# A change to a kernel

A Trainium2 kernel in raw Bass. Each change is traced through the code before it is run; then its result is given, and at the end why.

## The inputs

From the reference program:

~~~python
D_MODEL = 1024
BATCH = 1
SEQ = 512
DEPTH = 1
N_META = 16
BLOCK = 128
PAD = BLOCK - N_META
HEAD_DIM = 64
N_HEADS_A = 8
N_KV_A = 2
GROUP_A = N_HEADS_A // N_KV_A
WINDOW = 128
N_HEADS_B = 8
T5_BUCKETS = 32
T5_MAX_DIST = 128
PEER_HEADS = 8
PEER_NKEYS = 128
PEER_EXPERTS = PEER_NKEYS * PEER_NKEYS
PEER_DQ = 256
PEER_TOPK = 16
PEER_CHUNK = 128
LN_EPS = 1e-5
NEG = -1e30
DEEPNORM_ALPHA = (2 * DEPTH) ** 0.25
DEEPNORM_BETA = (8 * DEPTH) ** -0.25
FORGET_BIAS = 3.0
W_QA = N_HEADS_A * HEAD_DIM
W_KA = N_KV_A * HEAD_DIM
W_B = N_HEADS_B * HEAD_DIM
IN_SIZES = (W_QA, W_KA, W_KA, W_B, W_B, W_B, N_HEADS_B, D_MODEL, D_MODEL)
IN_VALUE_COLS = (False, False, True, False, False, True, False, False, False)
IN_COLS = W_QA + 2 * W_KA + 3 * W_B + N_HEADS_B + 2 * D_MODEL
kernel_name = 'hybrid_swa_fox_peer_block'
_drawn_inputs = setup_inputs
def setup_inputs(seed: int = 0) -> dict:
    key = jax.random.key(seed)
    ks = jax.random.split(key, 24)
    f32 = jnp.float32
    D = D_MODEL
    beta = DEEPNORM_BETA
    nrm = lambda k, shape, s: jax.random.normal(k, shape, f32) * s
    x = nrm(ks[0], (BATCH, SEQ, D), 1.0)
    meta_tokens = nrm(ks[1], (N_META, D), 1.0)
    emb_ln_g = 1.0 + nrm(ks[2], (D,), 0.02)
    emb_ln_b = nrm(ks[3], (D,), 0.02)
    rel_bias = nrm(ks[4], (T5_BUCKETS, N_HEADS_A), 0.5)
    in_keys = jax.random.split(ks[5], len(IN_SIZES))
    w_in = jnp.concatenate(
        [nrm(kk, (DEPTH, D, n), D ** -0.5 * (beta if isv else 1.0))
         for kk, n, isv in zip(in_keys, IN_SIZES, IN_VALUE_COLS)], axis=-1)
    b_in = nrm(ks[6], (DEPTH, IN_COLS), 0.02)
    f0 = W_QA + 2 * W_KA + 3 * W_B
    b_in = b_in.at[:, f0:f0 + N_HEADS_B].add(FORGET_BIAS)
    attn_sinks = nrm(ks[7], (DEPTH, N_HEADS_A), 0.5)
    w_pa = nrm(ks[8], (DEPTH, W_QA, D), W_QA ** -0.5 * beta)
    w_pb = nrm(ks[9], (DEPTH, W_B, D), W_B ** -0.5 * beta)
    w_o = nrm(ks[10], (DEPTH, D, D), D ** -0.5 * beta)
    ln1_g = 1.0 + nrm(ks[11], (DEPTH, D), 0.02)
    ln1_b = nrm(ks[12], (DEPTH, D), 0.02)
    peer_wq = nrm(ks[13], (DEPTH, D, PEER_HEADS * PEER_DQ), D ** -0.5)
    peer_subkeys = nrm(ks[14], (DEPTH, PEER_HEADS, 2, PEER_NKEYS, PEER_DQ // 2), (PEER_DQ // 2) ** -0.5)
    peer_u = nrm(ks[15], (DEPTH, PEER_EXPERTS, D), D ** -0.5 * beta)
    peer_v = nrm(ks[16], (DEPTH, PEER_EXPERTS, D), beta)
    ln2_g = 1.0 + nrm(ks[17], (DEPTH, D), 0.02)
    ln2_b = nrm(ks[18], (DEPTH, D), 0.02)
    return {'x': x, 'meta_tokens': meta_tokens, 'emb_ln_g': emb_ln_g, 'emb_ln_b': emb_ln_b,
            'rel_bias': rel_bias, 'w_in': w_in, 'b_in': b_in, 'attn_sinks': attn_sinks,
            'w_pa': w_pa, 'w_pb': w_pb, 'w_o': w_o, 'ln1_g': ln1_g, 'ln1_b': ln1_b,
            'peer_wq': peer_wq, 'peer_subkeys': peer_subkeys, 'peer_u': peer_u, 'peer_v': peer_v,
            'ln2_g': ln2_g, 'ln2_b': ln2_b}
def setup_inputs(seed=0):
    import zlib
    import numpy as np
    out = dict(_drawn_inputs(seed))
    spreads = {}
    factors = {'meta_tokens': 21.143,
     'rel_bias': 3.852,
     'attn_sinks': 64.0,
     'ln2_g': 8.243,
     'ln2_b': 8.334}
    for name, (base, spread) in spreads.items():
        noise = np.random.default_rng([zlib.crc32(name.encode()), seed]).standard_normal(out[name].shape)
        drawn = base * np.exp(spread * noise) if base else spread * noise
        out[name] = __import__('jax').numpy.asarray(drawn.astype(out[name].dtype))
    for name, factor in factors.items():
        out[name] = (out[name] * factor).astype(out[name].dtype)
    return out
~~~

## The kernel

This version passes the check below. Parts that the changes do not touch are left out, as marked.

~~~python
from contextlib import ExitStack
import numpy as np
import concourse.bass as bass
from concourse import mybir
P = 128
D = 1024
SEQ = 512
META = 16
COLS = SEQ + META
HALF = COLS // 2
KT = D // P
NBLK = SEQ // P
HEADS = 8
HD = 64
NKEYS = 128
TOPK = 16
# ... lines 17 to 22 left out
RING = 4
N_PROJ = 19
# ... lines 25 to 28 left out
FIRST_MERGE = N_PROJ
N_GATE = 2 * (KT - 1)
# ... lines 31 to 35 left out
UNITS = 2 * NBLK * HEADS
# ... lines 37 to 41 left out
CHUNK = 8
BATCHES = DENSE // CHUNK
STORED = 16
STORES = DENSE // STORED
STORE_PARTS = 4
VGROUP = 8
GATHERS = 7
SLOTS = HEADS * TOPK
# ... lines 50 to 58 left out
SEARCHES = sorted([(FIRST_PQ + 4 + 2 * h, FIRST_PQ + 5 + 2 * h, 0, h) for h in range(HEADS)] +
# ... lines 60 to 73 left out
COEF = 16
def items_per_step():
    vector = [1.16] * (2 * NKEYS)
    for first, second in zip(UNIT_FIRST, UNIT_SECOND):
# ... lines 78 to 81 left out
    for at in DECODE:
# ... lines 83 to 85 left out
    for at in BATCH_AT:
        vector[at] += 2.55 if at > TURN[-1] else 1.85
        tensor[at + 3] += 0.95
    for s in range(NKEYS - AHEAD, 2 * NKEYS - AHEAD):
        vector[s] += 1.02
    for at in TURN[1:]:
        vector[at + 1] += 0.7
    share = 0.98
    while True:
        counts, room = [0] * (2 * NKEYS), 0.0
        for s in range(9, 2 * NKEYS - 4):
            room += share * tensor[s] - vector[s]
            most = 1 if NKEYS - 22 <= s < NKEYS + 6 else 2
            while room > 0 and counts[s] < most and sum(counts) < len(ITEMS):
                counts[s] += 1
                room -= 1.22 if ITEMS[sum(counts) - 1][0] == DOT else 1.29
            room = min(room, 1.2)
        if sum(counts) == len(ITEMS):
# ... lines 104 to 118 left out
class Chain:
    def __init__(self, eng, sem):
        self.eng, self.sem, self.n, self.past = eng, sem, 0, 0
    def mark(self, ins):
        ins.then_inc(self.sem, 1)
        self.n += 1
    def settle(self):
        self.eng.wait_ge(self.sem, self.n + self.past)
# ... lines 127 to 129 left out
    def link(self, ins):
        self.mark(ins)
        self.settle()
    def loop(self, i, each):
        self.start, self.each, self.past = self.n, each, i * each
    def end(self, times):
        assert self.n - self.start == self.each, (self.n - self.start, self.each)
        self.n = self.start + self.each * times
        self.past = 0
# ... lines 139 to 146 stand in the diff
        return [(0, META, None), (META, P, 0)] if n == 0 else [(0, P, n - 1), (P, P, n)]
    return [(0, META, None)] + [(META + P * b, P, b) for b in range(n + 1)]
def width_of(u):
    c, k, _ = pieces_of(u)[-1]
    return c + k
PAIRED = UNITS // 2
STEPS = [(u, u + 1) for u in range(0, PAIRED, 2)] + [(u,) for u in range(PAIRED, UNITS)]
N_STEPS = len(STEPS)
def placed(s):
    return [(u, i * width_of(u)) for i, u in enumerate(STEPS[s])]
def pieces_at(s):
    return [(u, first + c, keys, b) for u, first in placed(s) for c, keys, b in pieces_of(u)]
def has_meta(s):
    return sum(b is None for _, _, _, b in pieces_at(s))
TILES = [4] * 14 + [3] * 2 + [2] * 16 + [2, 2, 2, 2, 1, 1, 0, 0] + [0, 0, 0, 0, 2, 2, 2, 2]
def tiles_before(s):
    return sum(TILES[:s])
# ... lines 164 to 169 stand in the diff
          w_pq, subkeys, u_exp, v_exp, u_rows, norm_rows, out):
    ctx = ExitStack()
    with ctx:
        def sem(name):
            return ctx.enter_context(nc.semaphore(name))
        def place(stack, **specs):
            return [stack.enter_context(nc.sbuf_tensor(n, s, t)) for n, (s, t) in specs.items()]
        cst, ncol, bcol = place(ctx, cst=([P, C_COLS], F32), ncol=([P, 4 * KT], F32), bcol=([P, N_PROJ + 16], F32))
        raw, hi, lo = place(ctx, raw=([P, RING, D], F32), hi=([P, RING, D], F32R), lo=([P, RING, D], F32R))
        with ExitStack() as s:
            tok, gain_shift = place(s, tok=([P, NBLK, D], F32), gain_shift=([P, 2, D], F32))
        hT_hi, hT_lo = place(ctx, hT_hi=([P, KT, COLS], F32R), hT_lo=([P, KT, COLS], F32R))
# ... lines 182 to 186 left out
        one = cst[:, C_ONE:C_ONE + 1]
        spare, = place(ctx, spare=([P, 1], F32))
        with ExitStack() as s:
            biasA, qaT = place(s, biasA=([P, HEADS, 2 * P], F32), qaT=([P, 4, SEQ], F32))
        with ExitStack() as s:
            late_gates, = place(s, late_gates=([P, N_GATE // 2, SEQ], F32))
        acc, = place(ctx, acc=([P, KT, SEQ], F32))
        with ExitStack() as s:
            xin, xT = place(s, xin=([P, 5, D], F32), xT=([P, 2, COLS], F32))
            stats, mv, rs = place(s, stats=([P, 5, 12], F32), mv=([P, 5, 2], F32), rs=([P, 4, 5], F32))
        with ExitStack() as s:
            vT, logf = place(s, vT=([P, 5, COLS], F32), logf=([HEADS, 6, COLS], F32))
        with ExitStack() as s:
            oT_hi, oT_lo = place(s, oT_hi=([P, 2, 4, SEQ], F32R), oT_lo=([P, 2, 4, SEQ], F32R))
            with ExitStack() as t:
# ... lines 202 to 208 stand in the diff
                    relb, buck, wrow = place(v, relb=([BUCKETS, HEADS], F32), buck=([BUCKETS, 3 * P], F32),
                                             wrow=([HEADS, 2, 3 * P], F32))
                early_gates, = place(t, early_gates=([P, N_GATE // 2, SEQ], F32))
            gate, mix = place(s, gate=([P, 2, 2, SEQ], F32), mix=([P, 2, 2, SEQ], F32))
            m_hi, m_lo = place(s, m_hi=([P, KT, SEQ], F32R), m_lo=([P, KT, SEQ], F32R))
        with ExitStack() as s:
            diag, unit_h = place(s, diag=([P, 2 * NBLK, P], F32), unit_h=([P, 2, SEQ], F32))
            stats1, mv1, rs1 = place(s, stats1=([P, NBLK, 24], F32), mv1=([P, NBLK, 2], F32), rs1=([P, 5, NBLK], F32))
        with ExitStack() as s:
# ... lines 218 to 246 left out
            with ExitStack() as t:
                act_t, act_hi, act_lo = place(t, act_t=([P, RING, DENSE], F32), act_hi=([P, RING, DENSE], F32R),
                                              act_lo=([P, RING, DENSE], F32R))
                gate_even, _, gate_odd = place(t, gate_even=([P, STORES, VGROUP * STORED], F32),
# ... lines 251 to 255 left out
        psS = ctx.enter_context(nc.psum_tensor("psS", [P, 2, 2 * SEQ], F32))
        psT = ctx.enter_context(nc.psum_tensor("psT", [P, 2 * SEQ], F32))
        psO = ctx.enter_context(nc.psum_tensor("psO", [P, 2, SEQ], F32))
        banks = [psS[:, 0, 0:SEQ], psS[:, 0, SEQ:], psS[:, 1, 0:SEQ], psS[:, 1, SEQ:],
                 psT[:, 0:SEQ], psT[:, SEQ:], psO[:, 0, :], psO[:, 1, :]]
# ... lines 261 to 264 left out
        wide = [psS[:, 0, :], psS[:, 1, :], psT[:, :], psO[:, :, :].rearrange("p o q -> p (o q)")]
        w_dram = nc.dram_tensor("w_dram", [P, HEADS, 3 * P], F32).ap()
        c_dram = nc.dram_tensor("c_dram", [HEADS, COLS], F32).ap()
# ... lines 268 to 270 left out
        idx_dram = nc.dram_tensor("idx_dram", [EXTRA, SLOTS], U32).ap()
        g_dram = nc.dram_tensor("g_dram", [EXTRA, SLOTS], F32).ap()
        v_rows = v_exp.rearrange("b a d -> (b a) d")
        cst_in, bias_in, x_in, keys_in = sem("cst_in"), sem("bias_in"), [sem(f"x_in{t}") for t in range(5)], sem("keys_in")
        landed = [sem(f"landed{r}") for r in range(RING)]
        hi_done, lo_done, slab_used = sem("hi_done"), sem("lo_done"), sem("slab_used")
        std_done, norm_done, turned, xT_done, hT_hi_done, hT_lo_done = (
            sem("std_done"), sem("norm_done"), sem("turned"), sem("xT_done"), sem("hT_hi_done"), sem("hT_lo_done"))
        evacuated = sem("evacuated")
        z_done, soft_done, c_done, c_out, ck_in, c_turned = (
# ... lines 281 to 288 stand in the diff
        r_done, h_done = sem("r_done"), sem("h_done")
        r_turned, r_stats_done, var1_done, std1_done = sem("r_turned"), sem("r_stats_done"), sem("var1_done"), sem("std1_done")
        rs1_done, diag_done, shift_done, spread_done, unit_done = (
            sem("rs1_done"), sem("diag_done"), sem("shift_done"), sem("spread_done"), sem("unit_done"))
        ones_set = sem("ones_set")
        sk_hi_done, sk_done, pq_hi_done, pq_lo_done, sc_mm, sc_done = (
            sem("sk_hi_done"), sem("sk_done"), sem("pq_hi_done"), sem("pq_lo_done"), sem("sc_mm"), sem("sc_done"))
        gelu_done, now_used, decoded = sem("gelu_done"), sem("now_used"), sem("decoded")
        sc_out, now_in = [sem(f"sc_out{r}") for r in range(2)], [sem(f"now_in{r}") for r in range(2)]
        gelu_out = [sem(f"gelu_out{r}") for r in range(RING)]
        less_done, g_exp_done, g_done, idx_turned, gT_hi_done, idx_done = (
            sem("less_done"), sem("g_exp_done"), sem("g_done"), sem("idx_turned"), sem("gT_hi_done"), sem("idx_done"))
        hotAB_done, hot_done, hot_lo_done = sem("hotAB_done"), sem("hot_done"), sem("hot_lo_done")
        G_mm, G_act = sem("G_mm"), sem("G_act")
        more_out, more_idx_in, more_g_in = sem("more_out"), sem("more_idx_in"), sem("more_g_in")
        repeated = sem("repeated")
        gates_out = [sem(f"gates_out{r}") for r in range(2)]
        gel_in_s, gate_in_s = [sem(f"gel_in{r}") for r in range(RING)], [sem(f"gate_in{r}") for r in range(2)]
        act_done, ahi_done, alo_done = sem("act_done"), sem("ahi_done"), sem("alo_done")
        row_turned, row_done = sem("row_turned"), sem("row_done")
        gat_in, item_done, coef_done = [sem(f"gat_in{r}") for r in range(GATHERS)], sem("item_done"), sem("coef_done")
        v_mm, y_added = sem("v_mm"), sem("y_added")
        out_turned, tok_done, out_sent = sem("out_turned"), sem("tok_done"), sem("out_sent")
        rows_in, var2_done, std2_done = sem("rows_in"), sem("var2_done"), sem("std2_done")
        act_step, dve_step = sem("act_step"), sem("dve_step")
# ... lines 314 to 316 left out
        stores_of = [sum(staging(q) == r for q in range(STORES)) for r in range(2)]
        def slab_source(n):
            if n < FIRST_MERGE:
                return w_proj[n]
            if n < FIRST_OUT:
                return w_merge[n - FIRST_MERGE]
# ... lines 323 to 329 left out
        def load(sp, n):
            if n >= RING:
                sp.wait_ge(lo_done, n - RING + 1)
            sp.dma_start(raw[:, n % RING, :], slab_source(n)).then_inc(landed[n % RING], 16)
        def split_hi(act, n):
            act.wait_ge(landed[n % RING], 16 * (n // RING + 1))
            if n >= RING:
                act.wait_ge(slab_used, n - RING + 1)
            nc.scalar.activation(hi[:, n % RING, :], raw[:, n % RING, :], ACT.Copy).then_inc(hi_done, 1)
        def split_lo(dve, n):
            dve.wait_ge(hi_done, n + 1)
            nc.vector.tensor_tensor(lo[:, n % RING, :], raw[:, n % RING, :], hi[:, n % RING, :].bitcast(F32),
                                    ALU.subtract).then_inc(lo_done, 1)
# ... lines 343 to 350 left out
        def gate_bank(v):
            return psS[:, v % 2, SEQ:] if v < N_GATE - 1 else psO[:, 0, :]
        def gate_input(v):
            half = N_GATE // 2
            return early_gates[:, v, :] if v < half else late_gates[:, v - half, :]
        def exp_count(s):
            return sum(2 if unit_of(u)[0] else 1 for step in STEPS[:s + 1] for u in step)
# ... lines 358 to 360 left out
        def _(sp):
            for t in range(NBLK):
                sp.dma_start(xin[:, t, :], x[t * P:(t + 1) * P, :]).then_inc(x_in[t], 16)
            sp.dma_start(xin[0:META, NBLK, :], meta).then_inc(x_in[NBLK], 16)
            sp.dma_start(cst[:, :], consts).then_inc(cst_in, 16)
            sp.dma_start(ncol[:, :], norm_cols).then_inc(cst_in, 16)
            sp.dma_start(bcol[:, :], b_cols).then_inc(cst_in, 16)
            for n in range(RING):
                load(sp, n)
            sp.dma_start(relb[:, :], rel_bias).then_inc(bias_in, 16)
            sp.dma_start(buck[:, :], buckets).then_inc(bias_in, 16)
            sp.dma_start(wrow[:, 1, :], outside).then_inc(bias_in, 16)
            sp.dma_start(snk[:, 0, :], sinks.partition_broadcast(P)).then_inc(bias_in, 16)
            for n in range(RING, LAST):
                load(sp, n)
                for k in range(NBLK * HEADS):
                    if UNIT_FIRST[k] + 5 == n:
                        _, _, t, h = SEARCHES[k]
# ... lines 379 to 398 left out
                if v == 20:
                    sp.wait_ge(slab_used, FIRST_V)
# ... lines 401 to 407 left out
        def _(pool):
# ... lines 409 to 415 left out
            pool.dma_start(c_dram[:, 0:META], logf[:, 5, SEQ:COLS]).then_inc(c_out, 16)
            pool.dma_start(c_dram[:, META:COLS], logf[:, 5, 0:SEQ]).then_inc(c_out, 16)
# ... lines 418 to 437 left out
        def _(act):
# ... lines 439 to 443 left out
            for k in range(KT):
# ... lines 445 to 447 left out
                nc.scalar.activation(xT[:, k % 2, :], psS[:, k % 2, 0:COLS], ACT.Identity, scale=ncol[:, k:k + 1],
                                     bias=ncol[:, KT + k:KT + k + 1]).then_inc(xT_done, 1)
                act.wait_ge(xT_done, k + 1)
                nc.scalar.activation(hT_hi[:, k, :], xT[:, k % 2, :], ACT.Copy).then_inc(hT_hi_done, 1)
# ... lines 452 to 458 left out
            for b in range(NBLK + 1):
                act.wait_ge(v_turned, b + 1)
                if b < NBLK:
                    nc.scalar.activation(vN[:, b, :], psS[:, b % 2, 0:640], ACT.Copy).then_inc(v_ready, 1)
                else:
                    nc.scalar.activation(vM[:, :], psT[0:META, 0:640], ACT.Copy).then_inc(v_ready, 1)
            for s in range(N_STEPS + 4):
                if s < N_STEPS:
                    act.wait_ge(nmax_done, s + 1)
                    if s >= 2:
                        act.wait_ge(p_turned, s - 1)
                    for u, first in placed(s):
                        window, n, h, tile, half = unit_of(u)
                        if window:
                            nc.scalar.activation(sexp[:, u:u + 1], snk[:, 0, h:h + 1], ACT.Exp,
                                                 bias=nmax[:, u:u + 1]).then_inc(exp_done, 1)
                        cols = slice(first, first + width_of(u))
                        nc.scalar.activation(pexp[:, s % 2, cols], psS[:, s % 2, cols], ACT.Exp,
                                             bias=nmax[:, u:u + 1], accum_out=rsum[:, 0, u:u + 1]).then_inc(exp_done, 1)
                v = slab_ended(s - 1)
                if v is not None:
                    act.wait_ge(slab_used, FIRST_MERGE + v + 1)
                    tile = N_PROJ + 8 * (v % 2) + v // 2
                    nc.scalar.activation(gate_input(v), gate_bank(v), ACT.Identity,
# ... lines 483 to 496 stand in the diff
                w = block_ended(s - 3)
                if w is not None:
                    act.wait_ge(pv_mm, s - 2)
                    nc.scalar.activation(oT_hi[:, w // NBLK, :, (w % NBLK) * P:(w % NBLK + 1) * P],
                                         psO[:, w % 2, :].rearrange("p (t q) -> p t q", t=4),
                                         ACT.Copy).then_inc(o_hi_done, 1)
            for j in range(2):
                split_hi(act, FIRST_MERGE + N_GATE + j + AHEAD)
            for m in range(KT):
# ... lines 506 to 508 left out
                for j in range(2):
                    if m < KT - 1:
                        nc.scalar.activation(gate[:, m % 2, j, :], gate_input(2 * m + j), ACT.Sigmoid).then_inc(gate_done, 1)
                    else:
                        act.wait_ge(slab_used, FIRST_MERGE + N_GATE + j + 1)
                        nc.scalar.activation(gate[:, m % 2, j, :], psS[:, 1, j * SEQ:(j + 1) * SEQ], ACT.Sigmoid,
                                             bias=bcol[:, N_PROJ + 8 * j + m:N_PROJ + 8 * j + m + 1]).then_inc(gate_done, 1)
                act.wait_ge(mix_done, m + 1)
                nc.scalar.activation(m_hi[:, m, :], mix[:, m % 2, 0, :], ACT.Copy).then_inc(m_hi_done, 1)
# ... lines 518 to 522 left out
            for t in range(NBLK):
                nc.scalar.activation(diag[:, NBLK + t, :], ident, ACT.Copy, scale=rs1[:, 4, t:t + 1]).then_inc(shift_done, 1)
# ... lines 525 to 532 left out
            nc.scalar.activation(sk_hi[:, :, :], sk_raw[:, :, :], ACT.Copy).then_inc(sk_hi_done, 1)
            for q in range(N_PQ + 1):
                if q < N_PQ:
                    n = FIRST_PQ + q
                    split_hi(act, n + AHEAD)
                    act.wait_ge(slab_used, n + 1)
                    if q >= 2:
                        act.wait_ge(sc_mm, q - 1)
                    nc.scalar.activation(pq_hi[:, q % 2, :], pq_bank(q), ACT.Copy).then_inc(pq_hi_done, 1)
                if q >= 1:
# ... lines 543 to 545 left out
                    nc.scalar.activation(sc[:, (q - 1) % 2, :], banks[4 + (q - 1) % 4], ACT.Copy).then_inc(sc_done, 1)
# ... lines 547 to 549 left out
            def rows_of_first_block():
# ... lines 551 to 553 left out
                nc.scalar.activation(y_row[:, :], wide[2], ACT.Copy, scale=ALPHA).then_inc(row_done, 1)
# ... lines 555 to 570 left out
            def hot_low_parts(b):
                r, at = b % 2, b * CHUNK % P
# ... lines 573 to 588 left out
            def gelu_of_dots(c):
                act.wait_ge(item_done, DOTS_DONE[COEF * (c + 1) - 1])
                cols = slice(COEF * c, COEF * (c + 1))
                nc.scalar.activation(coef[:, cols], dots[:, cols], ACT.Gelu).then_inc(coef_done, 1)
            def norm_of_row_std(cols):
                nc.scalar.activation(rs2[:, 0, cols], mv2[:, cols, 1], ACT.Sqrt, bias=eps).then_inc(std2_done, 1)
            split_hi(act, FIRST_U + AHEAD)
            act.wait_ge(h_done, KT)
            nc.scalar.activation(y_more[:, :].rearrange("p (k t s) -> p k t s", k=KT, s=PARTS),
                                 acc[:, :, SEQ - EXTRA:SEQ].unsqueeze(3).to_broadcast([P, KT, EXTRA, PARTS]),
                                 ACT.Copy).then_inc(repeated, 1)
            evacuated_batches = stored_parts = gelu_chunks = 0
            for s in range(2 * NKEYS):
                v = s - NKEYS
                if v + AHEAD >= 0 and v + AHEAD < NKEYS:
                    w = v + AHEAD
                    act.wait_ge(act_done, w + 1)
                    if w >= RING:
                        act.wait_ge(slab_used, FIRST_V + w - RING + 1)
                    nc.scalar.activation(act_hi[:, w % RING, :], act_t[:, w % RING, :], ACT.Copy).then_inc(ahi_done, 1)
                if s < NKEYS:
                    act.wait_ge(slab_used, FIRST_U + s + 1)
# ... lines 611 to 622 left out
                if s in TURN:
                    act.wait_ge(idx_turned, TURN.index(s))
                    nc.scalar.activation(gT_hi[:, :], banks[5][:, 0:P], ACT.Copy, scale=GATE_SCALE).then_inc(gT_hi_done, 1)
# ... lines 626 to 646 left out
        def _(dve):
# ... lines 648 to 655 left out
            for t in range(NBLK + 1):
                rows = P if t < NBLK else META
# ... lines 658 to 669 left out
            for t in range(NBLK + 1):
                rows = P if t < NBLK else META
# ... lines 672 to 681 left out
            for n in range(N_PROJ):
                split_lo(dve, n + AHEAD)
                dve.wait_ge(slab_used, n + 1)
# ... lines 685 to 695 left out
                if 1 <= n <= 4 or 7 <= n <= 10:
                    dst = (qaT[:, n - 1, :] if n <= 4 else qbT[:, n - 7, :])
                    V.tensor_scalar(dst, square, bias, HD ** -0.5, ALU.add, ALU.mult).then_inc(evacuated, 1)
                else:
                    dst = kaT[:, :] if n == 5 else vT[:, 0, :] if n == 6 else (
# ... lines 701 to 706 left out
                    else:
                        V.tensor_scalar(halves(dst), ps, bias, None, ALU.add).then_inc(evacuated, 1)
                if n == 3:
# ... lines 710 to 715 left out
                    V.tensor_tensor_scan(logf[:, 5, 0:SEQ], logf[:, 1, 0:SEQ], logf[:, 4, 0:SEQ],
                                         logf[:, 5, COLS - 1:COLS], ALU.mult, ALU.add).then_inc(c_done, 1)
                if n == N_EARLY + 2:
                    dve.wait_ge(bias_in, 64)
                    dve.wait_ge(w_mm, 1)
                    V.tensor_tensor(wrow[:, 0, :], psO[0:HEADS, 0, 0:3 * P], wrow[:, 1, :], ALU.add).then_inc(w_done, 1)
# ... lines 722 to 727 left out
            for s in range(N_STEPS + 5):
                last_step = 1 <= s <= N_STEPS
                if last_step:
                    u0, u1 = STEPS[s - 1][0], STEPS[s - 1][-1] + 1
                def sum_done():
                    if last_step:
                        dve.wait_ge(exp_done, exp_count(s - 1))
# ... lines 735 to 740 left out
                if s < N_STEPS:
                    u, count = STEPS[s][0], len(STEPS[s])
                    window, n, h, tile, half = unit_of(u)
                    L = width_of(u)
                    S = psS[:, s % 2, 0:count * L].rearrange("p (g k) -> p g k", g=count)
                    dve.wait_ge(s_mm, s + 1)
                    if window:
# ... lines 748 to 753 left out
                        V.tensor_tensor(nmax[:, u:u + count], nmax[:, u:u + count], snk[:, 1, h:h + count],
                                        ALU.min).then_inc(nmax_done, 1)
                    else:
# ... lines 757 to 765 left out
                        V.tensor_reduce(nmax[:, u:u + count], S, AX.X, ALU.max, negate=True).then_inc(nmax_done, 1)
# ... lines 767 to 771 left out
                if last_step:
# ... lines 773 to 775 left out
                    ins.then_inc(p_done, 1)
# ... lines 777 to 780 left out
                if w is not None:
                    dve.wait_ge(o_hi_done, w + 1)
                    cols = slice((w % NBLK) * P, (w % NBLK + 1) * P)
                    V.tensor_tensor(oT_lo[:, w // NBLK, :, cols], psO[:, w % 2, :].rearrange("p (t q) -> p t q", t=4),
                                    oT_hi[:, w // NBLK, :, cols].bitcast(F32), ALU.subtract).then_inc(o_lo_done, 1)
            for j in range(2):
                split_lo(dve, FIRST_MERGE + N_GATE + j + AHEAD)
            for m in range(KT):
                split_lo(dve, FIRST_MIX + m + AHEAD)
                dve.wait_ge(slab_used, FIRST_MIX + m + 1)
# ... lines 791 to 808 left out
            for m in range(KT):
# ... lines 810 to 814 left out
                dve.wait_ge(slab_used, FIRST_OUT + m + 1)
# ... lines 816 to 843 left out
            def top_first(k):
                _, _, t, h = SEARCHES[k]
                r = k % 2
                cols = slice(h * TOPK, (h + 1) * TOPK)
                first, second = slice(h * TOPK, h * TOPK + 8), slice(h * TOPK + 8, (h + 1) * TOPK)
# ... lines 849 to 874 left out
            def top_second(k):
                _, _, t, h = SEARCHES[k]
                first, second = slice(h * TOPK, h * TOPK + 8), slice(h * TOPK + 8, (h + 1) * TOPK)
# ... lines 878 to 930 left out
            def gate_weights(t):
# ... lines 932 to 935 left out
                dst = g_row[:, 0:SLOTS] if t == 0 else best[:, t % 2, :]
# ... lines 937 to 958 left out
            def hot(b):
# ... lines 960 to 962 left out
                first = b * CHUNK % P
# ... lines 964 to 975 left out
            def weights_of_dots(c):
# ... lines 977 to 979 left out
                cols = slice(COEF * c, COEF * (c + 1))
                own.mark(V.tensor_tensor(coef[:, cols], coef[:, cols], g_row[:, cols], ALU.mult))
            def item(i):
# ... lines 983 to 999 left out
                if j > 0:
                    dve.wait_ge(item_done, max(a + 1 for a, it in enumerate(ITEMS) if it == (AXPY, j - 1)))
# ... lines 1002 to 1022 left out
            for s in range(2 * NKEYS):
# ... lines 1024 to 1026 left out
                if 0 <= v + AHEAD < NKEYS:
# ... lines 1028 to 1038 left out
                    at = w % VGROUP * STORED
                    V.tensor_tensor(act_t[:, w % RING, :].rearrange("p (q t) -> p q t", t=STORED),
                                    gel_in[:, w % RING, :].rearrange("p (q t) -> p q t", t=STORED),
                                    gate_in[g % 2][:, :, at:at + STORED], ALU.mult).then_inc(act_done, 1)
                if 0 <= v + 2 < NKEYS:
                    w = v + 2
                    dve.wait_ge(ahi_done, w + 1)
                    if w >= RING:
                        dve.wait_ge(slab_used, FIRST_V + w - RING + 1)
# ... lines 1048 to 1070 left out
            def row_var(cols):
                own.settle()
                V.tensor_copy(rs2[:, 1, cols], mv2[:, cols, 1]).then_inc(var2_done, 1)
# ... lines 1074 to 1115 left out
        def _(pe):
            mm, turn = nc.tensor.matmul, nc.tensor.transpose
            def slab(n, slot, out_ap, x_h, x_l, ks, ends=(True, True)):
                for a, (k, kx) in enumerate(ks):
                    wh, wl = slab_parts(slot, k)
                    last = split_product(out_ap, wh, wl, x_h(kx), x_l(kx), ends[0] and a == 0,
                                         ends[1] and a == len(ks) - 1)
                return last
            def tokens(k):
                return hT_hi[:, k, 0:SEQ]
            def tokens_lo(k):
# ... lines 1127 to 1129 left out
            for k in range(KT + 1):
                if k < KT:
# ... lines 1132 to 1139 left out
                    turn(psS[:, k % 2, SEQ:COLS], xin[0:META, NBLK, k * P:(k + 1) * P],
                         ident[0:META, 0:META]).then_inc(turned, 1)
                if k >= 1:
                    j = k - 1
                    if j == 0:
                        pe.wait_ge(lo_done, N_EARLY)
                    pe.wait_ge(hT_lo_done, k)
                    for n in range(N_EARLY):
                        halves = [slice(0, HALF), slice(HALF, COLS)] if n == 0 else [slice(0, SEQ)]
                        for b, cols in enumerate(halves):
                            out_ap = banks[4 + b][:, 0:HALF] if n == 0 else banks[5 + n]
                            last = slab(n, n, out_ap, lambda k: hT_hi[:, k, cols], lambda k: hT_lo[:, k, cols],
                                        [(j, j)], ends=(j == 0, j == KT - 1))
                        if j == KT - 1:
                            last.then_inc(slab_used, 1)
            pe.wait_ge(xT_done, KT)
            for n in range(N_EARLY, N_PROJ):
                pe.wait_ge(lo_done, n + 1)
                if n >= N_EARLY + 2:
                    pe.wait_ge(evacuated, n - 1)
                if n == N_EARLY + 2:
                    pe.wait_ge(bias_in, 64)
                    mm(psO[0:HEADS, 0, 0:3 * P], relb[:, :], buck[:, :], start=True, stop=True).then_inc(w_mm, 1)
                if 1 <= n <= 4 or 7 <= n <= 10:
                    last = slab(n, n % RING, psS[:, n % 2, 0:SEQ], tokens, tokens_lo, all_k)
                else:
                    for b in range(2):
                        half = slice(b * HALF, (b + 1) * HALF)
                        last = slab(n, n % RING, psS[:, n % 2, b * SEQ:b * SEQ + HALF], lambda k: hT_hi[:, k, half],
                                    lambda k: hT_lo[:, k, half], all_k)
                last.then_inc(slab_used, 1)
                if n == 6:
                    pe.wait_ge(c_done, 1)
                    for b in range(NBLK):
                        last = turn(psO[:, 1, b * HEADS:(b + 1) * HEADS], logf[:, 5, b * P:(b + 1) * P],
# ... lines 1175 to 1177 left out
            for b in range(NBLK + 1):
                if 2 <= b < NBLK:
                    pe.wait_ge(v_ready, b - 1)
                for f in range(5):
                    if b < NBLK:
                        last = turn(psS[:, b % 2, f * P:(f + 1) * P], vT[:, f, b * P:(b + 1) * P], ident)
                    else:
                        last = turn(psT[0:META, f * P:(f + 1) * P], vT[:, f, SEQ:COLS], ident)
                last.then_inc(v_turned, 1)
            pe.wait_ge(v_ready, NBLK + 1)
            def key_runs(u):
                runs = []
                for c, width, b in pieces_of(u):
                    k = 0 if b is None else META + b * P
                    if runs and runs[-1][2] == k:
                        runs[-1] = (*runs[-1][:2], k + width)
                    else:
                        runs.append((c, k, k + width))
                c, k0, k1 = runs[-1]
# ... lines 1197 to 1230 stand in the diff
                        pe.wait_ge(pT_done, s - 1)
                        pe.wait_ge(pM_done, max(1, meta_count(s - 2)))
                    at = at_meta = 0
                    for _, c, width, b in pieces_at(s - 1):
                        src = pexp[:, (s - 1) % 2, c:c + width]
                        if b is None:
                            last = turn(psT[0:META, SEQ + at_meta:SEQ + at_meta + P], src, ident)
                            at_meta += P
                        else:
                            last = turn(psT[:, at:at + P], src, ident)
                            at += P
                    last.then_inc(p_turned, 1)
# ... lines 1243 to 1267 stand in the diff
                slab(n, n % RING, psS[:, 1, j * SEQ:(j + 1) * SEQ], tokens, tokens_lo, all_k).then_inc(slab_used, 1)
            pe.wait_ge(o_lo_done, 2 * NBLK)
            for m in range(KT):
                n = FIRST_MIX + m
                pe.wait_ge(lo_done, n + 1)
                if m == 1:
                    pe.wait_ge(gate_in_done, N_GATE)
                if m >= 2:
                    pe.wait_ge(mix_done, m - 1)
                for e in range(2):
                    last = slab(n, n % RING, banks[4 + 2 * (m % 2) + e], lambda k: oT_hi[:, e, k, :],
                                lambda k: oT_lo[:, e, k, :], [(4 * e + k, k) for k in range(4)])
                last.then_inc(slab_used, 1)
            pe.wait_ge(ones_set, 1)
            def turn_sum(k):
# ... lines 1283 to 1285 left out
                for t in range(NBLK):
                    at = (t % 2 * 2 + k % 2) * P
                    last = turn(sum_bank(k // 2, t)[:, at:at + P], acc[:, k, t * P:(t + 1) * P], ident)
# ... lines 1289 to 1291 left out
            for m in range(N_OUT):
                n = FIRST_OUT + m
                pe.wait_ge(lo_done, n + 1)
                if m >= 2:
                    pe.wait_ge(r_done, m - 1)
                for k in range(KT):
                    if m == 0:
                        pe.wait_ge(m_lo_done, k + 1)
                    last = slab(n, n % RING, psS[:, m % 2, 0:SEQ], lambda k: m_hi[:, k, :], lambda k: m_lo[:, k, :],
                                [(k, k)], ends=(k == 0, k == KT - 1))
                last.then_inc(slab_used, 1)
# ... lines 1303 to 1305 left out
            for part, (done, bank) in enumerate(((diag_done, 1), (shift_done, 3))):
                pe.wait_ge(done, NBLK)
                for t in range(NBLK):
                    last = mm(banks[bank][:, t * P:(t + 1) * P], ones[:, :], diag[:, part * NBLK + t, :],
                              start=True, stop=True)
                last.then_inc(spread_done, 1)
            for q in range(3):
                pe.wait_ge(lo_done, FIRST_PQ + q + 1)
            for k in range(KT):
                pe.wait_ge(hT_lo_done, KT + k + 1)
                for q in range(3):
                    n = FIRST_PQ + q
                    last = slab(n, n % RING, pq_bank(q), tokens, tokens_lo, [(k, k)], ends=(k == 0, k == KT - 1))
                    if k == KT - 1:
                        last.then_inc(slab_used, 1)
            for q in range(3, N_PQ + 1):
                if q < N_PQ:
                    n = FIRST_PQ + q
                    pe.wait_ge(lo_done, n + 1)
                    if q >= 4:
                        pe.wait_ge(pq_lo_done, q - 1 if q >= 6 else q - 3)
                    slab(n, n % RING, pq_bank(q), tokens, tokens_lo, all_k).then_inc(slab_used, 1)
# ... lines 1328 to 1341 left out
            def gate_matrices(b):
# ... lines 1343 to 1347 left out
                for c in range(CHUNK):
                    dst = banks[4 + 2 * r + c // 4][:, (c % 4) * P:(c % 4 + 1) * P]
# ... lines 1350 to 1363 left out
            for s in range(NKEYS):
                n = FIRST_U + s
                pe.wait_ge(lo_done, n + 1)
                if s >= RING:
                    pe.wait_ge(gelu_done, s - RING + 1)
                slab(n, n % RING, banks[s % RING][:, 0:DENSE], dense, dense_lo, all_k).then_inc(slab_used, 1)
# ... lines 1370 to 1397 left out
            for v in range(NKEYS - 2):
                pe.wait_ge(lo_done, FIRST_V + v + 1)
# ... lines 1400 to 1402 left out
                last.then_inc(slab_used, 1)
            pe.wait_ge(lo_done, LAST)
# ... lines 1405 to 1440 left out
def kernel(x, meta_tokens, emb_ln_g, emb_ln_b, rel_bias, w_in, b_in, attn_sinks, w_pa, w_pb, w_o,
# ... lines 1442 to 1444 left out
    a = {k: np.asarray(v) for k, v in dict(
        x=x, meta=meta_tokens, eg=emb_ln_g, eb=emb_ln_b, rel=rel_bias, w_in=w_in, b_in=b_in, sinks=attn_sinks, w_pa=w_pa,
        w_pb=w_pb, w_o=w_o, g1=ln1_g, b1=ln1_b, wq=peer_wq, sk=peer_subkeys, u=peer_u, v=peer_v, g2=ln2_g,
        b2=ln2_b).items()}
    order = [h + 4 * s for h in range(4) for s in range(2)]
# ... lines 1450 to 1454 left out
    pick = np.concatenate([np.arange(fb, fb + P)] + [np.arange(qa + h * HD, qa + (h + 1) * HD) for h in order] +
                          [np.arange(ka, ka + 2 * P), np.arange(qb, fb)])
    w_proj = tiles(win[:, pick])
    both = np.stack([tiles(win[:, ga:ga + D]), tiles(win[:, gb:gb + D]),
                     np.concatenate([tiles(a["w_pa"][0].reshape(HEADS, HD, D)[order].reshape(512, D)),
                                     tiles(a["w_pb"][0])], axis=2)], axis=1)
    w_merge = np.concatenate([both[:, :2].reshape(2 * KT, P, D), both[:, 2].reshape(KT, P, D)])
    bias = a["b_in"][0]
    b_cols = np.concatenate([bias[pick], bias[ga:ga + 2 * D]]).reshape(-1, P).T
    norm_cols = np.stack([a[n].reshape(KT, P) for n in ("eg", "eb", "g1", "b1")]).reshape(-1, P).T
# ... lines 1465 to 1471 stand in the diff
        "u_exp": a["u"][0].reshape(NKEYS, NKEYS, KT, P).transpose(1, 3, 2, 0).reshape(NKEYS, P, D),
        "v_exp": a["v"][0].reshape(NKEYS, NKEYS, D).transpose(1, 0, 2),
        "u_rows": a["u"][0].reshape(NKEYS, NKEYS, D).transpose(1, 0, 2).reshape(NKEYS * NKEYS, D),
        "norm_rows": np.stack([a["g2"][0], a["b2"][0]]),
    }
    nc = bacc.Bacc("TRN2", target_bir_lowering=False, num_devices=1)
    arrays, args = {}, []
    for name, v in ins.items():
        v = np.ascontiguousarray(v)
        arrays[f"in_{name}"] = v
# ... lines 1482 to 1486 left out
~~~

## The check

Each version is built for the chip and then run in the instruction-level simulator with its race detector on. The run must end, and the outputs must be finite and agree with the reference within bounds. A version can fail by a data race, a semaphore race, a deadlock, NaN or inf, wrong values, a read of memory that it has not written, or a refusal by the build. The simulator fills memory that was never written with NaN and refuses most reads of bytes that still belong to an earlier tile. The race detector takes semaphore waits and drains, with what follows from them, as order. Queue order serves between TensorE's matmuls and transposes, except in the row-tile case below; on another engine it does not order a compute instruction's write after an earlier compute instruction's read, whatever the distance. It also counts as data races, when nothing orders them, two engines on one PSUM bank and 32-partition quadrant, reads included; two matmuls from different row tiles of one tiling mode into one bank and quadrant; and two Pool instructions in which different Q7 cores both read or both write the same 16 partitions, the cores being counted from each operand's start partition. A wait on an engine's compute instruction covers its earlier compute instructions. Most reads of SBUF or PSUM bytes last written under another tensor's name are refused, padding included.

## Change 1, to the kernel above

~~~diff
--- before.py
+++ after.py
@@ -139,8 +139,7 @@
 def unit_of(u):
     window = u < UNITS // 2
     n, h = (u % (UNITS // 2)) // HEADS, u % HEADS
-    tile, half = (h % 4, h // 4) if window else (h // 2, h % 2)
-    return window, n, h, tile, half
+    return window, n, h, h // 2, h % 2
 def pieces_of(u):
     window, n, _, _, _ = unit_of(u)
     if window:
@@ -164,6 +163,10 @@
 def slab_ended(s):
     done, before = tiles_before(s + 1) // KT, tiles_before(s) // KT
     return done - 1 if 0 <= s < N_STEPS and done > before else None
+def paired_step(s):
+    return len(STEPS[s]) == 1
+def meta_slot(s, i):
+    return (s // 2 % 2, s % 2) if paired_step(s) else (s % 2, i)
 def block_ended(s):
     return STEPS[s][-1] // HEADS if 0 <= s < N_STEPS and STEPS[s][-1] % HEADS == HEADS - 1 else None
 def build(nc, x, meta, consts, buckets, outside, norm_cols, b_cols, rel_bias, sinks, w_proj, w_merge, w_out,
@@ -202,7 +205,7 @@
                 kaT, qbT, kbT = place(t, kaT=([P, COLS], F32), qbT=([P, 4, SEQ], F32), kbT=([P, 4, COLS], F32))
                 vN, vM = place(t, vN=([P, NBLK, 640], F32), vM=([META, 640], F32))
                 ckB, cq = place(t, ckB=([P, HEADS, COLS], F32), cq=([P, NBLK, HEADS], F32))
-                pexp, pT, pM = place(t, pexp=([P, 2, COLS], F32), pT=([P, 2, SEQ], F32), pM=([META, 2, 2, P], F32))
+                pexp, pT, pM = place(t, pexp=([P, 2, COLS], F32), pT=([P, 3, SEQ], F32), pM=([META, 2, 2, P], F32))
                 nmax, rsum, sexp, snk = place(t, nmax=([P, UNITS], F32), rsum=([P, 2, UNITS], F32),
                                               sexp=([P, UNITS], F32), snk=([P, 2, HEADS], F32))
                 with ExitStack() as v:
@@ -281,8 +284,8 @@
             sem("z_done"), sem("soft_done"), sem("c_done"), sem("c_out"), sem("ck_in"), sem("c_turned"))
         w_mm, w_done, w_stored, biasA_in = sem("w_mm"), sem("w_done"), sem("w_stored"), sem("biasA_in")
         v_turned, v_ready = sem("v_turned"), sem("v_ready")
-        s_mm, nmax_done, exp_done, p_done, p_turned, pT_done, pM_done = (
-            sem("s_mm"), sem("nmax_done"), sem("exp_done"), sem("p_done"), sem("p_turned"), sem("pT_done"), sem("pM_done"))
+        s_mm, head_mm, nmax_done, exp_done, p_done, p_turned, pT_done, pM_done = (
+            sem("s_mm"), sem("head_mm"), sem("nmax_done"), sem("exp_done"), sem("p_done"), sem("p_turned"), sem("pT_done"), sem("pM_done"))
         pv_mm, o_hi_done, o_lo_done = sem("pv_mm"), sem("o_hi_done"), sem("o_lo_done")
         gate_in_done = sem("gate_in_done")
         gate_done, mix_done, m_hi_done, m_lo_done = sem("gate_done"), sem("mix_done"), sem("m_hi_done"), sem("m_lo_done")
@@ -483,14 +486,16 @@
                                          bias=bcol[:, tile:tile + 1]).then_inc(gate_in_done, 1)
                 if 1 <= s <= N_STEPS:
                     act.wait_ge(p_turned, s)
-                    if s >= 3:
-                        act.wait_ge(pv_mm, s - 2)
+                    if s >= 4:
+                        act.wait_ge(pv_mm, s - 3)
                     cols = P * sum(b is not None for _, _, _, b in pieces_at(s - 1))
-                    nc.scalar.activation(pT[:, (s - 1) % 2, 0:cols], psT[:, 0:cols], ACT.Copy).then_inc(pT_done, 1)
+                    nc.scalar.activation(pT[:, (s - 1) % 3, 0:cols], psT[:, 0:cols], ACT.Copy).then_inc(pT_done, 1)
                     if has_meta(s - 1):
-                        cols = P * has_meta(s - 1)
-                        nc.scalar.activation(pM[:, (s - 1) % 2, :, :].rearrange("p g q -> p (g q)")[:, 0:cols],
-                                             psT[0:META, SEQ:SEQ + cols], ACT.Copy).then_inc(pM_done, 1)
+                        metas = has_meta(s - 1)
+                        slot, at = meta_slot(s - 1, 0)
+                        nc.scalar.activation(pM[:, slot, at:at + metas, :],
+                                             psT[0:META, SEQ:SEQ + P * metas].rearrange("p (g q) -> p g q", q=P),
+                                             ACT.Copy).then_inc(pM_done, 1)
                 v = slab_ended(s)
                 if v is not None:
                     split_hi(act, FIRST_MERGE + v + AHEAD)
@@ -1197,34 +1202,89 @@
                 if c + k1 - k0 > SEQ:
                     runs[-1:] = [(c, k0, k0 + SEQ - c), (SEQ, k0 + SEQ - c, k1)]
                 return runs
+            def score_pieces(u):
+                pieces = []
+                for c, k0, k1 in key_runs(u):
+                    parts = 2 if k1 - k0 >= 2 * P and not unit_of(u)[0] else 1
+                    each = (k1 - k0) // parts
+                    pieces += [(c + i * each, k0 + i * each, k0 + (i + 1) * each) for i in range(parts)]
+                return pieces
+            def score(r, u, first, piece):
+                window, n, h, tile, half = unit_of(u)
+                rows = slice(HD * half, HD * half + HD)
+                q = (qaT if window else qbT)[rows, tile, n * P:(n + 1) * P]
+                c, k0, k1 = piece
+                k = kaT[rows, k0:k1] if window else kbT[rows, tile, k0:k1]
+                return mm(psS[:, r % 2, first + c:first + c + k1 - k0], q, k, start=True, stop=True)
+            def scores_of_pair(r):
+                pe.wait_ge(exp_done, exp_count(r - 1))
+                units = [STEPS[r][0], STEPS[r + 1][0]]
+                if width_of(units[0]) > SEQ:
+                    pe.wait_ge(gate_in_done, N_GATE - 1)
+                pieces = score_pieces(units[0])
+                for a, piece in enumerate(pieces):
+                    for i, u in enumerate(units):
+                        last = score(r + i, u, 0, piece)
+                        if a == len(pieces) - 1:
+                            last.then_inc(s_mm, 1)
+            def gate_tile(done):
+                v, k = done // KT, done % KT
+                if k == 0:
+                    pe.wait_ge(lo_done, FIRST_MERGE + v + 1)
+                    if v >= 2:
+                        pe.wait_ge(gate_in_done, v - 1)
+                    if v == N_GATE - 1:
+                        pe.wait_ge(o_hi_done, 2 * NBLK - 1)
+                        pe.wait_ge(o_lo_done, 2 * NBLK - 1)
+                last = slab(FIRST_MERGE + v, (FIRST_MERGE + v) % RING, gate_bank(v), tokens, tokens_lo,
+                            [(k, k)], ends=(k == 0, k == KT - 1))
+                if k == KT - 1:
+                    last.then_inc(slab_used, 1)
+            def values_of(parts):
+                pieces = pieces_of(parts[0][0])
+                blocks = [0] * len(parts)
+                for a, (_, _, b) in enumerate(pieces):
+                    ends = dict(start=a == 0, stop=a == len(pieces) - 1)
+                    for i, (u, s, first, at_meta) in enumerate(parts):
+                        window, n, h, tile, half = unit_of(u)
+                        w = u // HEADS
+                        if w >= 2 and h == 0 and a == 0:
+                            pe.wait_ge(o_hi_done, w - 1)
+                            pe.wait_ge(o_lo_done, w - 1)
+                        f = half * HD if window else P + h * HD
+                        dst = psO[HD * half:HD * half + HD, w % 2, tile * P:(tile + 1) * P]
+                        if b is None:
+                            slot, at = meta_slot(s, at_meta)
+                            last = mm(dst, vM[:, f:f + HD], pM[:, slot, at, :], **ends)
+                        else:
+                            at = first + blocks[i] * P
+                            last = mm(dst, vN[:, b, f:f + HD], pT[:, s % 3, at:at + P], **ends)
+                            blocks[i] += 1
+                        if a == len(pieces) - 1 and (not window or i == 1):
+                            last.then_inc(pv_mm, 1)
             for s in range(-1, N_STEPS + 2):
                 r = s + 1
-                if r < N_STEPS:
+                tiles_now = range(tiles_before(max(s, 0)), tiles_before(s + 1))
+                if r < N_STEPS and paired_step(r):
+                    if r % 2 == 0:
+                        scores_of_pair(r)
+                    for done in tiles_now:
+                        gate_tile(done)
+                elif r < N_STEPS:
                     if r >= 2:
                         pe.wait_ge(exp_done, exp_count(r - 2))
-                    for u, first in placed(r):
-                        window, n, h, tile, half = unit_of(u)
-                        rows = slice(HD * half, HD * half + HD)
-                        if width_of(u) > SEQ:
-                            pe.wait_ge(gate_in_done, N_GATE - 1 - r % 2)
-                        q = (qaT if window else qbT)[rows, tile, n * P:(n + 1) * P]
-                        for c, k0, k1 in key_runs(u):
-                            k = kaT[rows, k0:k1] if window else kbT[rows, tile, k0:k1]
-                            last = mm(psS[:, r % 2, first + c:first + c + k1 - k0], q, k, start=True, stop=True)
-                    last.then_inc(s_mm, 1)
-                for done in range(tiles_before(max(s, 0)), tiles_before(s + 1)):
-                    v, k = done // KT, done % KT
-                    if k == 0:
-                        pe.wait_ge(lo_done, FIRST_MERGE + v + 1)
-                        if v >= 2:
-                            pe.wait_ge(gate_in_done, v - 1)
-                        if v == N_GATE - 1:
-                            pe.wait_ge(o_hi_done, 2 * NBLK - 1)
-                            pe.wait_ge(o_lo_done, 2 * NBLK - 1)
-                    last = slab(FIRST_MERGE + v, (FIRST_MERGE + v) % RING, gate_bank(v), tokens, tokens_lo,
-                                [(k, k)], ends=(k == 0, k == KT - 1))
-                    if k == KT - 1:
-                        last.then_inc(slab_used, 1)
+                    (u0, first0), (u1, first1) = placed(r)
+                    piece, = score_pieces(u0)
+                    score(r, u0, first0, piece).then_inc(head_mm, 1)
+                    for done in tiles_now[:1]:
+                        gate_tile(done)
+                    pe.wait_ge(head_mm, r + 1)
+                    score(r, u1, first1, piece).then_inc(s_mm, 1)
+                    for done in tiles_now[1:]:
+                        gate_tile(done)
+                else:
+                    for done in tiles_now:
+                        gate_tile(done)
                 if 1 <= s <= N_STEPS:
                     pe.wait_ge(p_done, s)
                     if s >= 2:
@@ -1243,25 +1303,12 @@
                 if s >= 2:
                     pe.wait_ge(pT_done, s - 1)
                     pe.wait_ge(pM_done, max(1, meta_count(s - 2)))
-                    at = at_meta = 0
-                    for u in STEPS[s - 2]:
-                        window, n, h, tile, half = unit_of(u)
-                        w = u // HEADS
-                        if w >= 2 and h == 0:
-                            pe.wait_ge(o_hi_done, w - 1)
-                            pe.wait_ge(o_lo_done, w - 1)
-                        f = half * HD if window else P + h * HD
-                        dst = psO[HD * half:HD * half + HD, w % 2, tile * P:(tile + 1) * P]
-                        pieces = pieces_of(u)
-                        for a, (_, _, b) in enumerate(pieces):
-                            ends = dict(start=a == 0, stop=a == len(pieces) - 1)
-                            if b is None:
-                                last = mm(dst, vM[:, f:f + HD], pM[:, s % 2, at_meta, :], **ends)
-                                at_meta += 1
-                            else:
-                                last = mm(dst, vN[:, b, f:f + HD], pT[:, s % 2, at:at + P], **ends)
-                                at += P
-                    last.then_inc(pv_mm, 1)
+                    if not paired_step(s - 2):
+                        u0, u1 = STEPS[s - 2]
+                        second = P * sum(b is not None for _, _, b in pieces_of(u0))
+                        values_of([(u0, s - 2, 0, 0), (u1, s - 2, second, 1)])
+                    elif s % 2 == 1:
+                        values_of([(STEPS[s - 3][0], s - 3, 0, 0), (STEPS[s - 2][0], s - 2, 0, 0)])
             for j in range(2):
                 n = FIRST_MERGE + N_GATE + j
                 pe.wait_ge(lo_done, n + 1)
@@ -1465,7 +1512,7 @@
     cst, hot, outside = constants()
     ins = {
         "x": a["x"][0], "meta": a["meta"], "consts": cst, "buckets": hot, "outside": outside, "norm_cols": norm_cols,
-        "b_cols": b_cols, "rel_bias": a["rel"], "sinks": a["sinks"][0],
+        "b_cols": b_cols, "rel_bias": a["rel"][:, order], "sinks": a["sinks"][0][order],
         "w_proj": w_proj.reshape(N_PROJ, P, D), "w_merge": w_merge,
         "w_out": tiles(a["w_o"][0]).reshape(N_OUT, P, D), "w_pq": tiles(a["wq"][0]).reshape(N_PQ, P, D),
         "subkeys": a["sk"][0].reshape(2 * HEADS, NKEYS, P).transpose(2, 0, 1),
~~~

### Trace

1. Hunks in order.
- `unit_of`: window units now take `tile, half = h // 2, h % 2`, which changes the row half of qaT/kaT and the psO destination.
- New `paired_step` (true for single-unit steps) and `meta_slot` (pM indices).
- pT grows from 2 to 3 slots of [P, SEQ] fp32.
- New semaphore `head_mm`.
- ScalarE: the pT copy goes to slot `(s - 1) % 3` and waits `pv_mm >= s - 3`; the pM copy goes to `meta_slot(s - 1, 0)`.
- TensorE: `score_pieces`, `score`, `scores_of_pair`, `gate_tile`, `values_of`; in window steps two scores into psS with a `head_mm` wait between them.
- The value matmuls into psO go through `values_of`, interleaved between two units.
- Host: `rel_bias` and `sinks` are permuted by `order`.

2. Constants. UNITS = 64, PAIRED = 32, so steps 0..15 hold two window units, steps 16..47 one unit (u = s + 16), N_STEPS = 48. TILES sums to 56 + 6 + 32 + 10 + 8 = 112 = N_GATE * KT = 14 * 8, which agrees.

3. Head order. `order` = [0, 4, 1, 5, 2, 6, 3, 7]. qaT tile t, half s holds head order[2t + s]. The new h = 2 * tile + half is therefore the permuted index, and `sinks[order]`, `rel[:, order]` match it. The kv head is `half`: order[h] // 4 = h % 2, matching `f = half * HD` and `kaT[rows]`. `w_pa[order]` rows match the psO layout. The mapping is consistent.

4. `head_mm` count. One increment per window step r = 0..15, `score(r, u0, ...).then_inc(head_mm, 1)`; the wait is `r + 1`: 1 at r = 0, 8 at r = 7, 16 at r = 15. Only TensorE increments it and each wait is met by its own step's score. `piece, = score_pieces(u0)` needs one run: n = 0 merges (0,0,16) and (16,16,144) into one; n = 2 merges keys 144..272 and 272..400 into one. The unpacking holds.

5. Window scores and row tiles. u0 has rows 0:64, u1 rows 64:128, both into `psS[:, r % 2, 0:512]`, one bank, all 128 partitions. The Trainium skill, PSUM — Partial Sum Buffer, states that different row tiles may not write one bank at once and software must order them. Is u0(r) ordered before u1(r)? `pe.wait_ge(head_mm, r + 1)` closes it. Is u1(r - 2) ordered before u0(r) in that bank? `pe.wait_ge(exp_done, exp_count(r - 2))` follows from `nmax_done`, which follows `s_mm >= r - 1`, incremented on u1(r - 2). Ordered through ScalarE.

6. Pair scores, r = 16, 18, ..., 46. `score(r + i, u, 0, piece)` puts half 0 in `psS[:, 0]` and half 1 in `psS[:, 1]`, different banks. The wait `exp_count(r - 1)` covers the exp reads of both slots; those follow VectorE's work on the same step. `s_mm` gets two increments per pair: 17 and 18 for r = 16, 17, read as `s + 1`. Can the wait deadlock at s = 15? ScalarE step 15 needs `p_turned >= 14` (TensorE iteration 14) and `nmax_done >= 16` (score issued at iteration 14). ScalarE iteration 14 needs `p_turned >= 14` and `pv_mm >= 11`, both issued by iteration 14. No cycle.

7. Wide units, n = 3, r = 40..46: width 528, runs (0,0,512) and (512,512,528); the first splits into two of 256. The last piece lands in `psS[:, r % 2, SEQ:]`, the gate bank. `gate_in_done >= 13` needs gate 12, whose tiles end at 104 = tiles_before(38), read at ScalarE iteration 38 with waits met by TensorE iteration 38; the wait stands in iteration 39. Reachable, and it covers both slots. For n = 2: 400 splits into 200 + 200, inside one bank.

8. `pv_mm` counts. Window step: one increment at `i == 1`; after iteration s the value is s - 1, 16 after s = 17. Paired steps: issued at odd s = 19..49, two increments each: 18 at s = 19, 48 at s = 49. Step j complete still means j + 1, so `act.wait_ge(pv_mm, s - 2)` for `block_ended(s - 3)` holds. Odd steps end blocks, and the i = 1 matmul is issued last; the Trainium skill, TensorE: Matmul & The Clock Gate, states that matmuls start and end in program order.

9. pT with three slots. ScalarE iteration s writes slot of step s - 1, last read by values of step s - 4, complete at `pv_mm = s - 3`, which is the wait. At s = 20: step 19 into slot 1, step 16 read at TensorE iteration 19 (value 17). At s = 21: value 18. TensorE iteration 19 needs `pT_done >= 18`, from ScalarE iteration 18, which needs `pv_mm >= 15`. Safe and free of cycles.

10. Values into psO. Half 0 writes partitions 0:64 and half 1 partitions 64:128, so the two interleaved groups with `start` sit in different quadrants and the bit clearing does not cross. Meta matmuls have 16 rows from partition 0; no second row tile is involved. Legal as interleaved.

11. pM, which still has two slots, now under the weaker wait `pv_mm >= s - 3`. Window steps with meta are n = 0, steps 0..3, `has_meta` = 2, `meta_slot(s, 0)` = (s % 2, 0). Writes: iteration 1, step 0, `pM[:, 0, 0:2, :]`; iteration 2, step 1, slot 1; iteration 3, step 2, slot 0 again; iteration 4, step 3, slot 1. Reads: step 0 at TensorE iteration 2, `pM[:, slot, at, :]` with slot 0; step 1 at iteration 3.

12. Is the write at ScalarE iteration 3 ordered after the step 0 reads? The old `if s >= 3: act.wait_ge(pv_mm, s - 2)` gave `pv_mm >= 1` there; the new guard `s >= 4` gives none. `act.wait_ge(p_turned, 3)` is met by the transposes of TensorE iteration 3. In the code order these follow the value matmuls of iteration 2, which stand at the end of that iteration. The check takes a wait on an engine's compute instruction as covering its earlier compute instructions, so the step 0 reads are covered. At iteration 4, `p_turned >= 4` covers iteration 3's reads of slot 1 likewise. The suspicion closes on `act.wait_ge(p_turned, s)`.

13. pM in paired steps. Slot (s // 2 % 2, s % 2) repeats every four steps: 16 → (0,0), 17 → (0,1), 18 → (1,0), 19 → (1,1), 20 → (0,0). Step 20 is written at iteration 21 after `pv_mm >= 18`; step 16 was read by value 17. Reads wait `pM_done >= meta_count(s - 2)`, covering s - 3 too; the body of `meta_count` is left out.

14. Space. pT adds 2 KiB per partition inside scope `t`, shifting nmax, rsum, snk, relb and early_gates up by 2 KiB. Several allocations are left out, so neither the total nor the overlap with other scopes can be formed. Slot 2 is written at iteration 3 under the name pT before its read at TensorE iteration 4. VectorE lines for biasA and the normalisation are left out.

15. Weighing. No printed line leaves a race, a cycle or a wrong index. The riskiest new access is the second window score into the bank of the first from another row tile, closed by `pe.wait_ge(head_mm, r + 1)`; next is the pM rewrite at iteration 3, closed by `act.wait_ge(p_turned, s)`. The shifted addresses remain unchecked. The forecast is a pass.

Verdict before the run: it passes the check (chance of passing: 66 in 100).

### Result

The version passed the check. It also gave the right result on a Trainium2 chip.

## Why change 1 passed

A near version failed with a data race:

~~~text
PsumBankConflict: PSUM bank conflict (core 0): PE WRITE(psS) and the earlier PE WRITE(psS) both use PSUM bank 2, partitions 0-31, and nothing orders them: the earlier instruction is PE instruction #793 and engine PE is only synchronized with PE instructions through #791. PSUM collision: two Tensor Engine matmuls from different row tiles (stationary operands at SBUF partitions 0 and 64, tiling mode 64x128) write the same PSUM bank quadrant (partitions 0-127 and 0-127) without ordering. The PE array runs different row tiles of one tiling mode concurrently; on trn2 this is NRT error 1004 (PSUM_COLLISION) at 4 or more fp32 columns per matmul and silently wrong sums at 1-2 columns.
[cut]
~~~

From that version to this one:

~~~diff
--- before.py
+++ after.py
@@ -1276,10 +1276,8 @@
                     (u0, first0), (u1, first1) = placed(r)
                     piece, = score_pieces(u0)
-                    last = score(r, u0, first0, piece)
-                    if len(tiles_now) == 0:
-                        last.then_inc(head_mm, 1)
-                        pe.wait_ge(head_mm, 1)
+                    score(r, u0, first0, piece).then_inc(head_mm, 1)
                     for done in tiles_now[:1]:
                         gate_tile(done)
+                    pe.wait_ge(head_mm, r + 1)
                     score(r, u1, first1, piece).then_inc(s_mm, 1)
                     for done in tiles_now[1:]:
~~~

The riskiest place is the window step. With `h // 2, h % 2`, the two units of a step take rows 0:64 and 64:128 of qaT and kaT, and `placed(r)` puts both scores in `psS[:, r % 2, 0:512]`, one bank over all 128 partitions. The deciding rule comes from the Trainium skill, PSUM — Partial Sum Buffer, and the message agrees: matmuls from different row tiles may not write one bank unordered, and queue order does not order them. `score(r, u0, first0, piece).then_inc(head_mm, 1)` with `pe.wait_ge(head_mm, r + 1)` closes it on each of the 16 window steps, values 1 to 16.

The near version ordered the pair only `if len(tiles_now) == 0`, which holds at r = 0 alone: tiles_before(0) = 0 there, and every later window step has 3 or 4 gate tiles. From r = 1 it left only a gate tile between the scores. The message names psS bank 2, likely `psS[:, 1, 0:SEQ]`, with stationary operands at partitions 0 and 64. PE #793 is likely the u0 score of step 1 and the later write its u1 score. The message says trn2 raises error 1004 for this at 4 or more fp32 columns per matmul; no chip run of the near version is shown.

The trace in hindsight. Step 5 decided it, naming the row-tile pair in one bank and closing it on `pe.wait_ge(head_mm, r + 1)`, the line whose absence the near run punishes. Step 3 rested on left-out lines for which half of kaT and vT holds which kv head, and on the left-out VectorE use of biasA; step 13 on the left-out `meta_count`; step 14 left the space and the shifted addresses unchecked. The pass settles those doubts, and the chip run gave the right result.

To carry over. When a change makes two TensorE matmuls of one tiling mode with stationary operands at different row tiles write one PSUM bank and quadrant, check that a wait that covers the first, or a drain, stands before the second on every trip of the loop. The race detector does not take an unrelated matmul issued between them as order.
